# A change to a kernel

A Trainium2 kernel in raw Bass. Each change is traced through the code before it is run; then its result is given, and at the end why.

## The inputs

From the reference program:

~~~python
D_MODEL = 1024
BATCH = 1
SEQ = 256
DEPTH = 2
HEAD_DIM = 64
N_Q_HEADS = 8
N_KV_HEADS = 2
GQA_GROUP = N_Q_HEADS // N_KV_HEADS
ATTN_WIDTH = N_Q_HEADS * HEAD_DIM
KV_WIDTH = N_KV_HEADS * HEAD_DIM
N_CONV_GROUPS = 8
CONV_WIDTH = N_CONV_GROUPS * HEAD_DIM
MIX_WIDTH = ATTN_WIDTH + CONV_WIDTH
CONV_K = 3
WINDOW = 128
BLOCK = 128
D_FF = 2816
NORM_EPS = 1e-6
Q_END = ATTN_WIDTH
K_END = Q_END + KV_WIDTH
V_END = K_END + KV_WIDTH
CB_END = V_END + CONV_WIDTH
CC_END = CB_END + CONV_WIDTH
CH_END = CC_END + CONV_WIDTH
IN_WIDTH = CH_END
DEPTH_2 = 1
N_META = 16
GRID_W = 64
EPS = 1e-6
MLA_HEADS = 8
MLA_NOPE = 128
MLA_ROPE = 64
MLA_V = 128
MLA_Q_RANK = 256
MLA_KV_RANK = 256
MLA_WIDTH = MLA_HEADS * MLA_V
ROPE_BASE = 10000.0
Q_BLOCK = 128
NA_HEADS = 16
NA_HEAD_DIM = 64
NA_WIDTH = NA_HEADS * NA_HEAD_DIM
NA_WIN_R = 8
NA_WIN_C = 16
D_INNER = MLA_WIDTH + NA_WIDTH
IN_SIZES = (MLA_Q_RANK, MLA_KV_RANK, MLA_ROPE, MLA_WIDTH, NA_WIDTH, NA_WIDTH, NA_WIDTH, NA_WIDTH)
def setup_inputs(seed=0):
    out = dict(first_inputs(seed))
    for name, value in second_inputs(seed + 1).items():
        if name != "x":
            out[name + "_2"] = value
    return out
def setup_inputs(seed=0):
    import zlib
    import numpy as np
    out = dict(_drawn_inputs(seed))
    spreads = {}
    factors = {'attn_sink': 4.513,
     'norm_w_2': 6.012,
     'q_lat_norm_w_2': 8.0,
     'kv_lat_norm_w_2': 8.0,
     'mla_qn_w_2': 8.0,
     'mla_qpe_w_2': 8.0,
     'mla_kn_w_2': 8.0,
     'mla_kpe_w_2': 8.0,
     'na_q_norm_w_2': 8.0,
     'na_k_norm_w_2': 8.0,
     'na_meta_bias_2': 3.65}
    for name, (base, spread) in spreads.items():
        noise = np.random.default_rng([zlib.crc32(name.encode()), seed]).standard_normal(out[name].shape)
        drawn = base * np.exp(spread * noise) if base else spread * noise
        out[name] = jnp.asarray(drawn.astype(out[name].dtype))
    for name, factor in factors.items():
        out[name] = (out[name] * factor).astype(out[name].dtype)
    return out
~~~

## The kernel

This version passes the check below. Parts that the changes do not touch are left out, as marked.

~~~python
from contextlib import ExitStack
import numpy as np
import concourse.bass as bass
from concourse import mybir
F32 = mybir.dt.float32
F32R = mybir.dt.float32r
ACT = mybir.ActivationFunctionType
ALU = mybir.AluOpType
AX_X = mybir.AxisListType.X
P = 128
D = 1024
KT = D // P
T = 256
META = 16
TM = T + META
LAYERS = 2
FF = 2816
FT = FF // P
EPS = 1e-6
MASKED = -1e30
HEADS, HD, BLK = 8, 64, 128
QT = HEADS * HD // P
CT = 4
MH, MN, MR = 8, 128, 64
NH = 16
GW, WR, WC = 64, 4, 16
RELR, RELC = 15, 31
SLOTS = 4
LEAD = SLOTS - 1
PT8 = 8 * P
HALF = FT // 2
# ... lines 32 to 34 left out
def slot_uses(pieces, start=0):
# ... lines 36 to 38 left out
        self.pieces, self.start, self.before, self.w8, self.cols = pieces, start, before, w8, cols
# ... lines 40 to 43 left out
def plan_layer():
    phases, before, w8 = {}, [0] * SLOTS, 0
    for name, pieces, start, cols in (
        ("gu1", GU, 0, PT8), ("dn1", DN, 0, PTD), ("qkv", QKV, 0, PT8), ("conv", CONV, QKV % SLOTS, PT8),
        ("wout", WOUT, (QKV + CONV) % SLOTS, PT8), ("gu2", GU, 0, PT8), ("dn2", DN, 0, PTD),
    ):
        phases[name] = Phase(pieces, start, list(before), w8, cols)
        before = [b + u for b, u in zip(before, slot_uses(pieces, start))]
        if cols == PT8:
# ... lines 53 to 76 stand in the diff
G_HEAD = G_SINK + LAYERS * HEADS
HEAD_GAIN = {"kv": 0, "ql": 2, "kn": 4, "qn": 5, "kpe": 6, "qpe": 7, "naq": 8, "nak": 9}
SMALL = G_HEAD + 10
def build(nc, xT, metaT, w8, wd, small, mats, btab, rope, colmask, metabias, relbias, out):
    with ExitStack() as ctx:
        def sem(name):
            return ctx.enter_context(nc.semaphore(name))
        def sb(name, shape, dt=F32, stack=ctx):
            return stack.enter_context(nc.sbuf_tensor(name, shape, dt))
# ... lines 86 to 93 left out
        sg = sb("silu_gate", [P, 2, T])
        g32 = sb("gated_32", [P, 2, T])
# ... lines 96 to 100 left out
        O32 = sb("attn_out", [P, 2, D])
# ... lines 102 to 113 left out
        ident, ones64, rot = mat[:, 0, :], mat[:, 1, :], mat[:, 2, :]
# ... lines 115 to 126 left out
        with ExitStack() as second:
            yhi = sb("y_hi", [P, 16 * T], F32R, second)
            ylo = sb("y_lo", [P, 16 * T], F32R, second)
            kn = sb("k_heads", [P, 8, TM], F32, second)
            qn = sb("q_heads", [P, 8, T], F32, second)
# ... lines 132 to 137 stand in the diff
        bank = [ctx.enter_context(nc.psum_tensor(f"bank{i}", [P, 512], F32)) for i in range(8)]
        SCORE, TRANS, OUT, SUM = 4, 5, 6, 7
        raw_full = [sem(f"raw_full{s}") for s in range(SLOTS)]
        hi_ready = [sem(f"hi_ready{s}") for s in range(SLOTS)]
        lo_ready = [sem(f"lo_ready{s}") for s in range(SLOTS)]
        w_used = [sem(f"w_used{s}") for s in range(SLOTS)]
        x_loaded, c_loaded, b_loaded = sem("x_loaded"), sem("c_loaded"), sem("b_loaded")
        const_set, pad_set = sem("const_set"), sem("pad_set")
        sq_done = [sem(f"sq_done{p}") for p in range(2)]
        sq_used = [sem(f"sq_used{p}") for p in range(2)]
        ln_done, rstd_done = sem("ln_done"), sem("rstd_done")
        h32_done, h_hi, h_lo = sem("h32_done"), sem("h_hi_done"), sem("h_lo_done")
        x_ready = [sem(f"x_ready{p}") for p in range(2)]
        silu_done = [sem(f"silu_done{p}") for p in range(2)]
        g_mul = [sem(f"g_mul{p}") for p in range(2)]
        g_hi = [sem(f"g_hi_done{p}") for p in range(2)]
        g_lo = [sem(f"g_lo_done{p}") for p in range(2)]
        qkv_done = sem("qkv_done")
        cc_done, u_done, y_step = sem("cc_done"), sem("u_done"), sem("y_step")
        m_done, mix_hi, mix_lo = sem("m_done"), sem("mix_hi"), sem("mix_lo")
        sc_done, s_add, mx_done, nm_done = sem("sc_done"), sem("s_add"), sem("mx_done"), sem("nm_done")
        exp_done, den_done, rec_done = sem("exp_done"), sem("den_done"), sem("rec_done")
        tr_done, pt_done, pv_done, o_done = sem("tr_done"), sem("pt_done"), sem("pv_done"), sem("o_done")
        ot_done = sem("ot_done")
        fx_done = sem("fx_done")
        pj_done, pj_taken = sem("pj_done"), sem("pj_taken")
# ... lines 164 to 170 stand in the diff
            ph = PHASES[phase]
            return ph.uses(i, lap) + layer * LAYER_USES[ph.slot(i)]
        def uses2(i):
            return LAYERS * LAYER_USES[i % SLOTS] + i // SLOTS + 1
        def wait_output(eng, outs, n):
            piece = outs[n][2]
            if ends_piece(outs, n):
                eng.wait_ge(w_used[piece % SLOTS], uses2(piece))
            else:
                eng.wait_ge(pj_done, mid_outputs(outs, n))
        C_LOADS = 16 * 6
        @block.sync
        def _(sp):
            sp.dma_start(x[:, :, 0:T], xT).then_inc(x_loaded, 16)
            def load(src, cols, slot, count):
                sp.wait_ge(lo_ready[slot], count - 1)
                sp.dma_start(raw[:, slot, 0:cols], src).then_inc(raw_full[slot], 16)
            def load_phase(name, l, ffn=None):
                ph = PHASES[name]
                def piece(i, j):
# ... lines 191 to 214 left out
        def _(pool):
# ... lines 216 to 232 left out
        def _(act):
# ... lines 234 to 244 left out
            def split_ahead(name, nxt, l, i, j=0, last=True):
                ph, t = PHASES[name], i + LEAD
                if last and t >= ph.pieces:
                    n, t = PHASES[nxt], t - ph.pieces
                    split(n.slot(t), n.cols, uses(nxt, t, l + 1 if nxt == "gu1" else l))
                else:
                    split(ph.slot(t), ph.cols, uses(name, t, l, j))
            def square(p, count, src):
                act.wait_ge(sq_used[p], count - 1)
                act.activation(sq[:, p, 0:src.shape[-1]], src, ACT.Square).then_inc(sq_done[p], 1)
# ... lines 255 to 265 left out
            def gate_up(name, nxt, l, w):
                n11 = l * (2 * HALF) + w * HALF
                act.preload_act_table(ACT.Silu)
                def lap(j, last):
                    for r in range(SLOTS):
# ... lines 271 to 276 left out
                        else:
                            count = n11 + j + 1 + (HALF - 1 if last else 0)
# ... lines 279 to 297 left out
            def qkv(l):
                dst = [q32[:, j, :] for j in range(QT)] + [k32[:], v32[:].rearrange("p t c -> p (t c)")]
                for i in range(QKV):
                    split_ahead("qkv", "conv", l, i)
                    act.wait_ge(w_used[PHASES["qkv"].slot(i)], uses("qkv", i, l))
                    act.activation(dst[i], bank[i % 4][:, 0:T], ACT.Copy).then_inc(qkv_done, 1)
# ... lines 304 to 312 left out
                   .then_inc(exp_done, 1)
            def pt_first(l, h):
                act.wait_ge(tr_done, l * HEADS + h + 1)
# ... lines 316 to 326 stand in the diff
                        act.wait_ge(u_done, l * CT + jj)
                        act.activation(cc32[:], bank[2][:, 0:T], ACT.Copy).then_inc(cc_done, 1)
                    elif kind == 2:
                        act.wait_ge(m_done, l * CT + jj + 1)
                        act.activation(ghi[:, 4 + jj, :], m32[:, jj % 2], ACT.Copy).then_inc(mix_hi, 1)
                for j in range(QT):
                    act.wait_ge(ot_done, l * QT + j + 1)
                    act.activation(ghi[:, j, :], bank[4 + j][:, 0:T], ACT.Copy).then_inc(mix_hi, 1)
            def wout(l, q):
# ... lines 336 to 363 left out
            for k in range(KT):
                act.wait_ge(fx_done, k + 1)
                square(k % 2, 7 * 4 + k // 2 + 1, x[:, k, :])
            norm(7, TM, 6)
# ... lines 368 to 376 stand in the diff
                            c = st["latent"][i]
                            act.wait_ge(h32_done, 7 * KT + c + 1)
# ... lines 379 to 385 stand in the diff
                        m = st["normed"][members[-1]]
                        act.wait_ge(sq_used[m % 2], 32 + m // 2 + 1)
# ... lines 388 to 401 stand in the diff
                act.activation(PT[:, v % 2, 0:2 * BLK], bank[b][:, 0:2 * BLK], ACT.Copy)
                act.activation(PT[0:META, v % 2, 2 * BLK:3 * BLK], bank[b][0:META, 2 * BLK:3 * BLK],
# ... lines 404 to 409 stand in the diff
                        v = v0 + i
                        act.wait_ge(nm_done, LAYERS * HEADS + v + 1)
# ... lines 412 to 437 stand in the diff
                dve.wait_ge(hi_ready[slot], count)
                dve.tensor_tensor(wlo[:, slot, 0:cols], raw[:, slot, 0:cols],
                                  whi[:, slot, 0:cols].bitcast(F32), ALU.subtract).then_inc(lo_ready[slot], 1)
            def split_ahead(name, nxt, l, i, j=0, last=True):
                ph, t = PHASES[name], i + LEAD
                if last and t >= ph.pieces:
                    n, t = PHASES[nxt], t - ph.pieces
                    split(n.slot(t), n.cols, uses(nxt, t, l + 1 if nxt == "gu1" else l))
                else:
                    split(ph.slot(t), ph.cols, uses(name, t, l, j))
# ... lines 448 to 460 left out
            def gate_up(name, nxt, l, w):
                n11 = l * (2 * HALF) + w * HALF
                def lap(j, last):
                    for r in range(SLOTS):
# ... lines 465 to 467 left out
                        if r % 2:
                            count = n11 + j + 1 + (HALF - 1 if last else 0)
# ... lines 470 to 526 left out
            def conv(l):
                for i in range(CONV):
# ... lines 529 to 531 left out
                    slot, count = PHASES["conv"].slot(i), uses("conv", i, l)
# ... lines 533 to 563 left out
            def wout(l, q):
# ... lines 565 to 590 left out
            for k in range(KT):
                dve.scalar_tensor_tensor(out=x[:, k, 0:T], in0=x[:, k, 0:T], scalar=sml[:, 6 * KT + k:6 * KT + k + 1],
                                         in1=rs[:, 0, 0:T], op0=ALU.mult, op1=ALU.mult).then_inc(fx_done, 1)
            dve.wait_ge(fx_done, KT)
            norm(7, TM, 6)
            def split2(piece):
                if piece < SECOND:
                    split(piece % SLOTS, PT8, uses2(piece))
            def normed_dst(kind, k, c):
                if kind in latw:
                    return h32[:, c, 0:TOKENS[kind]]
# ... lines 602 to 610 stand in the diff
                        dve.wait_ge(rot_done, c + 1)
                        if c > 0:
                            dve.wait_ge(rope_done, c)
                        dve.tensor_tensor(Pr[:, 0, 0:nt], bank[SCORE][:, 0:nt], rop[:, 1, 0:nt], ALU.mult)
                        dve.tensor_tensor(Pr[:, 1, 0:nt], S[:, c % 2, 0:nt], rop[:, 0, 0:nt], ALU.mult)\
# ... lines 616 to 622 stand in the diff
                            c = st["latent"][i]
                            off, wid = latw[kind]
                            dve.wait_ge(h_hi, 7 * KT + c + 1)
# ... lines 626 to 632 stand in the diff
                            kind, k, _ = outs[i]
                            c = st["latent"].get(i, st["ropes"].get(i))
                            if i in st["ropes"] and c >= 2:
# ... lines 636 to 638 left out
                            ins = dve.scalar_tensor_tensor(
                                out=normed_dst(kind, k, c), in0=bank[i % 4][:, 0:nt], scalar=sml[:, gain:gain + 1],
                                in1=rs[:, g % 2, 0:nt], op0=ALU.mult, op1=ALU.mult)
                            if kind in latw:
# ... lines 643 to 658 stand in the diff
                dve.tensor_scalar(dst, bank[4 + v % 2][:, 0:width], rec[:, v % 32:v % 32 + 1], None, ALU.mult)\
# ... lines 660 to 665 stand in the diff
                        c = v % 32
                        dve.wait_ge(sc_done, LAYERS * HEADS + v + 1)
                        if mla:
                            dve.reduce_max(mx[:, c:c + 1], bank[v % 2][:, 0:TM], AX_X).then_inc(mx_done, 1)
                        else:
                            if t == 0:
                                dve.wait_ge(rel_ready, h + 1)
                            if i >= 2:
                                dve.wait_ge(exp_done, LAYERS * HEADS + v - 1)
                            dve.scalar_tensor_tensor(
                                out=S[:, v % 2, 0:T], in0=bank[v % 2][:, 0:T], scalar=HD ** -0.5,
                                in1=rel[:, h % 2, 2 - 2 * t:6 - 2 * t, :].rearrange("p r c -> p (r c)"),
                                op0=ALU.mult, op1=ALU.add).then_inc(s_add, 1)
                            dve.scalar_tensor_tensor(
                                out=S[:, v % 2, T:TM], in0=bank[v % 2][:, T:TM], scalar=HD ** -0.5,
                                in1=metab[:, h, :], op0=ALU.mult, op1=ALU.add).then_inc(s_add, 1)
                            dve.wait_ge(s_add, LAYERS * HEADS + 2 * (i + 1))
                            dve.reduce_max(mx[:, c:c + 1], S[:, v % 2, 0:TM], AX_X).then_inc(mx_done, 1)
                        dve.wait_ge(mx_done, LAYERS * HEADS + v + 1)
                        dve.tensor_scalar(nm[:, c:c + 1], mx[:, c:c + 1], -(MLA_SCALE if mla else 1.0), None,
                                          ALU.mult).then_inc(nm_done, 1)
                    if i >= 1 and i <= units:
                        v = v0 + i - 1
                        denominators(LAYERS * HEADS + v, v % 32, v % 32 + 1, False)
# ... lines 690 to 720 stand in the diff
                h, lo = whi[:, slot, t * P:(t + 1) * P], wlo[:, slot, t * P:(t + 1) * P]
                pe.matmul(o, h, xh, start=first, stop=False)
                pe.matmul(o, h, xl, start=False, stop=False)
                return pe.matmul(o, lo, xh, start=False, stop=last)
            def hcols(k, n=T):
                return hhi[:, k * TM:k * TM + n], hlo[:, k * TM:k * TM + n]
            def tile8(o, slot, n=T):
                for k in range(KT):
                    mm = product(o, slot, k, *hcols(k, n), k == 0, k == KT - 1)
                mm.then_inc(w_used[slot], 1)
            def first_pair(o0, o1, slot0, slot1, q):
# ... lines 732 to 735 left out
                a.then_inc(w_used[slot0], 1)
# ... lines 737 to 756 left out
            def down(name, l, w, q):
                n11 = l * (2 * HALF) + w * HALF
                def lap(j, first):
                    for r in range(SLOTS):
                        p, half = r // 2, r % 2
# ... lines 762 to 766 left out
                        for k in range(HALF):
                            f = half * HALF + k
                            mm = product(bank[p][:, 0:T], r, k, ghi[:, f, :], glo[:, f, :], f == 0, f == FT - 1)
# ... lines 770 to 824 left out
            def conv(l):
# ... lines 826 to 840 left out
                for j in range(QT):
                    for t in range(2):
                        tr = pe.transpose(bank[4 + j][:, t * P:(t + 1) * P], O32[:, t, j * P:(j + 1) * P], ident)
                    tr.then_inc(ot_done, 1)
            order = list(range(QT, QT + CT)) + list(range(QT))
            def wout(l, q):
# ... lines 847 to 858 left out
                for o in range(2, KT):
# ... lines 860 to 862 left out
                    for k in range(KT):
                        mm = product(bank[o % 2][:, 0:T], slot, k, ghi[:, k, :], glo[:, k, :], k == 0, k == KT - 1)
# ... lines 865 to 881 left out
            for k in range(KT):
                if k == 0:
                    pe.wait_ge(rstd_done, 7)
                sum_squares(k % 2, 7 * 4 + k // 2 + 1, k == 0, k == KT - 1, TM)
            def begin(piece):
                pe.wait_ge(lo_ready[piece % SLOTS], uses2(piece))
            def run(outs, n):
# ... lines 889 to 895 stand in the diff
                    for i in range(KT):
                        mm = product(o[:, 0:TOKENS[kind]], slot, i, *hcols(i, TOKENS[kind]), i == 0, i == KT - 1)
                elif kind in ("kn", "qn", "qpe"):
# ... lines 899 to 901 left out
                    if k == 0:
                        pe.wait_ge(pj_taken, 2 if kind == "kn" else 5)
                    for i in range(2):
                        c = src + i * wid
                        mm = product(o[:, 0:TOKENS[kind]], slot, 2 * (k % 4) + i, yhi[:, c:c + wid],
                                     ylo[:, c:c + wid], i == 0, i == 1)
                elif kind == "uv":
                    tt = k % 3
# ... lines 910 to 913 left out
                    for i in range(2):
# ... lines 915 to 918 left out
                        mm = pe.matmul(o[:], yhi[:, c:c + P], wl, start=False, stop=i == 1)
                else:
                    tt = k % 3
                    def values(kp_, tile):
# ... lines 923 to 929 stand in the diff
                            mm = pe.matmul(b[:], hhi[:, c:c + P], wl, start=False, stop=kp_ == 3 and i == 1)
                        return mm
                    if tt == 0:
                        for kp_ in range(3):
                            begin(piece - 3 + kp_)
                            for tile in range(3):
                                mm = values(kp_, tile)
                            mm.then_inc(w_used[(piece - 3 + kp_) % SLOTS], 1)
                        begin(piece)
                    mm = values(3, tt)
                mm.then_inc(w_used[slot] if last else pj_done, 1)
            def sums_of(outs, st, n):
                g = st["done_at"].get(n)
                if g is not None:
                    kind = outs[st["groups"][g][0]][0]
                    lhs = ones64 if NORM_WIDTH[kind] == 64 else ones[:]
                    if g - st["g0"] >= 2:
                        pe.wait_ge(rstd_done, 8 + g - 1)
                    for a, i in enumerate(st["groups"][g]):
                        m = st["normed"][i]
# ... lines 950 to 966 stand in the diff
                        if c >= 1:
# ... lines 968 to 973 stand in the diff
                o, pr = bank[2 + v % 2], Pr[:, v % 2]
                pe.transpose(o[:, 0:BLK], pr[:, 0:BLK], ident)
                pe.transpose(o[:, BLK:2 * BLK], pr[:, BLK:2 * BLK], ident)
                pe.transpose(o[0:META, 2 * BLK:3 * BLK], pr[:, 2 * BLK:TM], ident).then_inc(tr_done, 1)
            def values_of(v, h, width):
                pe.wait_ge(pt_done, LAYERS * HEADS + v + 1)
                pe.wait_ge(o_done, LAYERS * HEADS + v - 1)
                o, pt = bank[4 + v % 2][:, 0:width], PT[:, v % 2]
                c = slice(h * width, (h + 1) * width)
                pe.matmul(o, pt[:, 0:BLK], V[:, 0, c], start=True, stop=False)
# ... lines 984 to 989 stand in the diff
                        v, h, t = v0 + i, i // 2, i % 2
                        if i >= 2:
                            if mla:
                                pe.wait_ge(exp_done, LAYERS * HEADS + v - 1)
                            else:
                                pe.wait_ge(s_add, LAYERS * HEADS + 2 * (i - 1))
# ... lines 996 to 999 left out
                            pe.matmul(o, qp[r:r + MR, h // 2, tok], kp[r:r + MR, :], start=False, stop=True)\
                              .then_inc(sc_done, 1)
                        else:
# ... lines 1003 to 1050 stand in the diff
    before = 0 if outs is MLA else sum(not ends_piece(MLA, i) for i in range(len(MLA)))
    return before + sum(not ends_piece(outs, i) for i in range(n + 1))
def structure(outs, n0, g0, m0, base):
    st = {"n0": n0, "g0": g0, "groups": {}, "done_at": {}, "normed": {}, "latent": {}, "ropes": {}, "pieces": {}}
    g, seen = g0, base
    for n, (kind, k, piece) in enumerate(outs):
        st["pieces"][n] = list(range(seen, piece + 1))
        seen = piece + 1
        if kind in NORM_WIDTH:
            st["normed"][n] = m0 + len(st["normed"])
            if kind in ("kv", "ql"):
                st["latent"][n] = len(st["latent"])
            if kind in ("kpe", "qpe"):
                st["ropes"][n] = len(st["ropes"])
            st["groups"].setdefault(g, []).append(n)
            if kind not in ("kv", "ql") or k == 1:
                st["done_at"][n] = g
                g += 1
# ... lines 1069 to 1075 stand in the diff
    return w.reshape(k // P, P, n // P, P).transpose(0, 2, 1, 3)
def by_output(w):
    t = tiles(w)
    kt, nt = t.shape[:2]
    t = t.transpose(1, 0, 2, 3).reshape(nt * (kt // 8), 8, P, P)
    return t.transpose(0, 2, 1, 3).reshape(-1, P, PT8)
def short_k(w):
    t = tiles(w).transpose(1, 0, 2, 3)
    return t.reshape(-1, 8, P, P).transpose(0, 2, 1, 3).reshape(-1, P, PT8)
def by_columns(w):
    k, n = w.shape
    t = w.reshape(k // (2 * P), 2, P, n // 512, 512).transpose(3, 0, 2, 1, 4)
    return t.reshape(-1, P, PT8)
def kernel(**inputs):
# ... lines 1090 to 1094 left out
    pieces, downs = [], []
# ... lines 1096 to 1110 left out
        ffn("ffn2")
    w = a["w_in_2"][0]
    cut = np.cumsum([0, 256, 256, MR, D, D, D, D, D])
# ... lines 1114 to 1124 stand in the diff
    def twice(v):
        return np.concatenate([v, v])[:, None]
    norms = [a[n][l] for l in range(LAYERS) for n in ("ffn1_norm", "mix_norm", "ffn2_norm")]
    norms += [a["final_norm"], a["norm_w_2"][0]]
    conv = a["conv_w"].reshape(LAYERS, 3, CT, P).transpose(3, 0, 2, 1).reshape(P, -1)
# ... lines 1130 to 1170 left out
~~~

## The check

Each version is built for the chip and then run in the instruction-level simulator with its race detector on. The run must end, and the outputs must be finite and agree with the reference within bounds. A version can fail by a data race, a semaphore race, a deadlock, NaN or inf, wrong values, a read of memory that it has not written, or a refusal by the build. The simulator fills memory that was never written with NaN and refuses most reads of bytes that still belong to an earlier tile.

## Change 1, to the kernel above

~~~diff
--- before.py
+++ after.py
@@ -53,24 +53,29 @@
             w8 += pieces
     return phases, before
 PHASES, LAYER_USES = plan_layer()
-MLA_PIECES = 2 + 1 + 2 + 2 + 2 + 2 + 1
+MLA_PIECES = 2 + 1 + 2 + 2 + 2 + 2 + 1 + 8
 NA_PIECES = 24
-SECOND = MLA_PIECES + 8 + NA_PIECES + 8 + 16
+FILL = 8 + 8
+FILL0 = MLA_PIECES + NA_PIECES
+SECOND = FILL0 + FILL + 8
 def mla_outputs():
-    outs = [("kv", 0, 0), ("kv", 1, 1), ("kpe", 0, 2), ("ql", 0, 3), ("ql", 1, 4)]
-    outs += [("kn", h, 5 + h // 4) for h in range(MH)]
-    outs += [("uv", 3 * c + t, 7 + c) for c in range(2) for t in range(3)]
-    outs += [("qn", h, 9 + h // 4) for h in range(MH)]
-    outs += [("qpe", j, 11) for j in range(MH // 2)]
+    outs, piece = [], 0
+    for kinds in ([("kv", 0)], [("kv", 1)], [("kpe", 0)], [("ql", 0)], [("ql", 1)],
+                  [("uv", t) for t in range(3)], [("kn", h) for h in range(4)], [("kn", h) for h in range(4, 8)],
+                  [("uv", 3 + t) for t in range(3)], [("qn", h) for h in range(4)], [("qn", h) for h in range(4, 8)],
+                  [("qpe", j) for j in range(MH // 2)], *([("gate", j)] for j in range(8))):
+        outs += [(kind, k, piece) for kind, k in kinds]
+        piece += 1
     return outs
 def na_outputs():
-    base = MLA_PIECES + 8
+    base = MLA_PIECES
     outs = [("naq", j, base + j) for j in range(8)]
     outs += [("nak", j, base + 8 + j) for j in range(8)]
     outs += [("nav", 3 * c + t, base + 16 + 4 * c + 3) for c in range(2) for t in range(3)]
     return outs
+LAG = 2
 NORM_WIDTH = {"kv": 256, "kpe": 64, "ql": 256, "kn": 128, "qn": 128, "qpe": 64, "naq": 64, "nak": 64}
-TOKENS = {"kv": TM, "kpe": TM, "ql": T, "kn": TM, "qn": T, "qpe": T, "naq": T, "nak": TM}
+TOKENS = {"kv": TM, "kpe": TM, "ql": T, "kn": TM, "qn": T, "qpe": T, "naq": T, "nak": TM, "gate": T}
 G_NORM = 0
 G_CONV = G_NORM + 8 * KT
 G_SINK = G_CONV + LAYERS * CT * 3
@@ -132,6 +137,7 @@
             qp = sb("q_rope", [P, MH // 2, T], F32, second)
             V = sb("v_heads", [P, 3, D], F32, second)
             kp = sb("k_rope", [P, TM], F32, second)
+            sgate = sb("silu_all", [P, 8, T], F32, second)
             rel = sb("rel_bias", [P, 2, 6, GW], F32, second)
         QL0 = 2 * TM + P - META
         latw = {"kv": (0, TM), "ql": (QL0, T)}
@@ -164,7 +170,9 @@
         rot_done, rt_done, rope_done = sem("rot_done"), sem("rt_done"), sem("rope_done")
         rel_loaded = [sem(f"rel_loaded{p}") for p in range(2)]
         rel_ready = sem("rel_ready")
-        gs_done, y_done, y_hi, y_lo = sem("gs_done"), sem("y_done"), sem("y_hi_done"), sem("y_lo_done")
+        th_done = sem("th_done")
+        fill_taken = sem("fill_taken")
+        y_done, y_hi, y_lo = sem("y_done"), sem("y_hi_done"), sem("y_lo_done")
         res_done, stored = sem("res_done"), sem("stored")
         block = ctx.enter_context(nc.Block())
         def uses(phase, i, layer, lap=0):
@@ -316,11 +324,11 @@
                 act.activation(PT[:, h % 2], bank[TRANS][:, 0:3 * BLK], ACT.Copy).then_inc(pt_done, 1)
             def conv(l):
                 for i in range(CONV):
+                    split_ahead("conv", "wout", l, i)
                     if 0 <= i - 3 < HEADS:
                         pt_first(l, i - 3)
                     if 0 <= i - 1 < HEADS:
                         exp_first(l, i - 1)
-                    split_ahead("conv", "wout", l, i)
                     jj, kind = i // 3, i % 3
                     if kind == 0:
                         act.wait_ge(w_used[PHASES["conv"].slot(i)], uses("conv", i, l))
@@ -368,9 +376,21 @@
             def split2(piece):
                 if piece < SECOND:
                     split(piece % SLOTS, PT8, uses2(piece))
+            def gate_tanh(j, b):
+                if 2 <= j < 8:
+                    act.wait_ge(pj_taken, len(MLA) - 8 + j - 1)
+                elif j >= 10:
+                    act.wait_ge(fill_taken, j - 9)
+                act.activation(sg[:, j % 2], b[:, 0:T], ACT.Tanh, scale=0.5).then_inc(th_done, 1)
+            def y_high(y):
+                act.wait_ge(y_done, y + 1)
+                act.activation(yhi[:, y * T:(y + 1) * T], g32[:, y % 2], ACT.Copy).then_inc(y_hi, 1)
             def projections(outs, st):
-                for n in range(len(outs) + 3):
-                    g = st["done_at"].get(n - 2)
+                for n in range(len(outs) + 4):
+                    pieces = st["pieces"].get(n, [])
+                    for piece in pieces if len(pieces) == 1 else []:
+                        split2(piece + LEAD)
+                    g = st["done_at"].get(n - LAG - 1)
                     if g is not None and outs[st["groups"][g][0]][0] in latw:
                         for i in st["groups"][g]:
                             kind, k, _ = outs[i]
@@ -379,7 +399,8 @@
                             off, wid = latw[kind]
                             act.activation(yhi[:, off + k * wid:off + (k + 1) * wid], h32[:, c, 0:wid],
                                            ACT.Copy).then_inc(h_hi, 1)
-                    g = st["done_at"].get(n - 1)
+                    i = n - LAG
+                    g = st["done_at"].get(i)
                     if g is not None:
                         members = st["groups"][g]
                         kind = outs[members[0]][0]
@@ -388,14 +409,19 @@
                         if g - st["g0"] >= 2:
                             act.wait_ge(pj_taken, st["n0"] + st["groups"][g - 2][-1] + 1)
                         rstd(bank[6 + g % 2][:, 0:TOKENS[kind]], g % 2, NORM_WIDTH[kind], TOKENS[kind], 8 + g + 1)
-                    if n < len(outs):
-                        for piece in st["pieces"][n]:
-                            split2(piece + LEAD)
-                        if n in st["normed"]:
-                            kind = outs[n][0]
-                            m = st["normed"][n]
-                            wait_output(act, outs, n)
-                            square(m % 2, 32 + m // 2 + 1, bank[n % 4][:, 0:TOKENS[kind]])
+                    if 0 <= i < len(outs) and outs[i][0] == "gate":
+                        if outs[i][1] == 0:
+                            act.preload_act_table_set("exp_and_others")
+                        wait_output(act, outs, i)
+                        gate_tanh(outs[i][1], bank[i % 4])
+                    if n in st["normed"]:
+                        m = st["normed"][n]
+                        wait_output(act, outs, n)
+                        square(m % 2, 32 + m // 2 + 1, bank[n % 4][:, 0:TOKENS[outs[n][0]]])
+                    if outs is NA and 0 <= n - 2 < 8:
+                        y_high(n - 2)
+                    for piece in pieces if len(pieces) > 1 else []:
+                        split2(piece + LEAD)
             def probs_T(v):
                 act.wait_ge(tr_done, LAYERS * HEADS + v + 1)
                 b = 2 + v % 2
@@ -404,6 +430,7 @@
                                ACT.Copy).then_inc(pt_done, 1)
             def attention(v0, units, scale, from_psum):
                 for i in range(units + 2):
+                    m = i // 2
                     if i >= 2:
                         probs_T(v0 + i - 2)
                     if i < units:
@@ -412,26 +439,21 @@
                         src = bank[v % 2][:, 0:TM] if from_psum else S[:, v % 2, 0:TM]
                         act.activation(Pr[:, v % 2, 0:TM], src, ACT.Exp, bias=nm[:, v % 32:v % 32 + 1], scale=scale,
                                        accum_out=sums[:, v % 32:v % 32 + 1]).then_inc(exp_done, 1)
-            def gates(piece0, y0):
-                act.preload_act_table(ACT.Silu)
-                for j in range(8):
-                    y = y0 + j
-                    split2(piece0 + j + LEAD)
-                    act.wait_ge(w_used[(piece0 + j) % SLOTS], uses2(piece0 + j))
-                    if y >= 2:
-                        act.wait_ge(y_done, y - 1)
-                    act.activation(sg[:, j % 2], bank[j % 4][:, 0:T], ACT.Silu).then_inc(gs_done, 1)
-                    act.wait_ge(y_done, y + 1)
-                    act.activation(yhi[:, y * T:(y + 1) * T], g32[:, j % 2], ACT.Copy).then_inc(y_hi, 1)
+                    if not from_psum and i % 2 == 0 and m < FILL:
+                        split2(FILL0 + m + LEAD)
+                    if not from_psum and i % 2 and m < 8:
+                        act.wait_ge(w_used[(FILL0 + m) % SLOTS], uses2(FILL0 + m))
+                        gate_tanh(8 + m, bank[6 + m % 2])
             projections(MLA, ST_MLA)
             attention(0, 2 * MH, MLA_SCALE, True)
-            gates(MLA_PIECES, 0)
             act.preload_act_table_set("natural_log_exp_and_others")
             projections(NA, ST_NA)
+            act.preload_act_table_set("exp_and_others")
             attention(2 * MH, 2 * NH, 1.0, False)
-            gates(MLA_PIECES + 8 + NA_PIECES, 8)
-            for i in range(SECOND - 16, SECOND):
-                split2(i + LEAD)
+            for i in range(8):
+                y_high(8 + i)
+            for piece in range(FILL0 + FILL, SECOND):
+                split2(piece + LEAD)
         @block.vector
         def _(dve):
             def split(slot, cols, count):
@@ -602,9 +624,26 @@
                 if kind in ("kpe", "qpe"):
                     return S[:, c % 2, 0:TOKENS[kind]]
                 return {"kn": kn, "nak": kn, "qn": qn, "naq": qn}[kind][:, k, :]
+            def silu(count, j, b, taken):
+                dve.wait_ge(th_done, count + 1)
+                dve.scalar_tensor_tensor(out=sgate[:, j], in0=sg[:, count % 2], scalar=1.0, in1=b[:, 0:T],
+                                         op0=ALU.add, op1=ALU.mult).then_inc(taken, 1)
+            def y_product(y, b):
+                dve.wait_ge(ot_done, LAYERS * QT + y + 1)
+                if y >= 2:
+                    dve.wait_ge(y_lo, y - 1)
+                dve.scalar_tensor_tensor(out=g32[:, y % 2], in0=b[:, 0:T], scalar=0.5, in1=sgate[:, y % 8],
+                                         op0=ALU.mult, op1=ALU.mult).then_inc(y_done, 1)
+            def y_low(y):
+                dve.wait_ge(y_hi, y + 1)
+                dve.tensor_tensor(ylo[:, y * T:(y + 1) * T], g32[:, y % 2],
+                                  yhi[:, y * T:(y + 1) * T].bitcast(F32), ALU.subtract).then_inc(y_lo, 1)
             def projections(outs, st):
-                for n in range(len(outs) + 4):
-                    i = n - 3
+                for n in range(len(outs) + LAG + 3):
+                    pieces = st["pieces"].get(n, [])
+                    for piece in pieces if len(pieces) == 1 else []:
+                        split2(piece + LEAD)
+                    i = n - LAG - 2
                     if i in st["ropes"]:
                         c, nt = st["ropes"][i], TOKENS[outs[i][0]]
                         dst = kp[:] if outs[i][0] == "kpe" else qp[:, outs[i][1], :]
@@ -616,7 +655,7 @@
                            .then_inc(rt_done, 1)
                         dve.wait_ge(rt_done, c + 1)
                         dve.tensor_tensor(dst, Pr[:, 0, 0:nt], Pr[:, 1, 0:nt], ALU.add).then_inc(rope_done, 1)
-                    g = st["done_at"].get(n - 2)
+                    g = st["done_at"].get(n - LAG - 1)
                     if g is not None and outs[st["groups"][g][0]][0] in latw:
                         for i in st["groups"][g]:
                             kind, k, _ = outs[i]
@@ -626,7 +665,7 @@
                             dve.tensor_tensor(ylo[:, off + k * wid:off + (k + 1) * wid], h32[:, c, 0:wid],
                                               yhi[:, off + k * wid:off + (k + 1) * wid].bitcast(F32), ALU.subtract)\
                                .then_inc(pj_taken, 1)
-                    g = st["done_at"].get(n - 1)
+                    g = st["done_at"].get(n - LAG)
                     if g is not None:
                         dve.wait_ge(rstd_done, 8 + g + 1)
                         for i in st["groups"][g]:
@@ -643,16 +682,23 @@
                                 ins.then_inc(h32_done, 1)
                             else:
                                 ins.then_inc(pj_taken, 1)
-                    if n < len(outs):
-                        for piece in st["pieces"][n]:
-                            split2(piece + LEAD)
-                        kind, k, _ = outs[n]
+                    i = n - LAG
+                    if 0 <= i < len(outs):
+                        kind, k, _ = outs[i]
                         if kind in ("uv", "nav"):
                             c, tt = divmod(k, 3)
                             np_ = P if tt < 2 else META
-                            wait_output(dve, outs, n)
-                            dve.tensor_copy(V[0:np_, tt, c * 512:(c + 1) * 512], bank[n % 4][0:np_, :])\
+                            wait_output(dve, outs, i)
+                            dve.tensor_copy(V[0:np_, tt, c * 512:(c + 1) * 512], bank[out_bank(outs, i)][0:np_, :])\
                                .then_inc(pj_taken, 1)
+                        if kind == "gate":
+                            silu(k, k, bank[i % 4], pj_taken)
+                    if outs is NA and 0 <= n - 3 < 8:
+                        y_low(n - 3)
+                    if outs is NA and 0 <= n - 1 < 8:
+                        y_product(n - 1, bank[4 + (n - 1) % 2])
+                    for piece in pieces if len(pieces) > 1 else []:
+                        split2(piece + LEAD)
             def out_second(v, width, dst):
                 dve.wait_ge(pv_done, LAYERS * HEADS + v + 1)
                 dve.wait_ge(rec_done, LAYERS * HEADS + v + 1)
@@ -660,6 +706,7 @@
                    .then_inc(o_done, 1)
             def attention(v0, units, width, mla):
                 for i in range(units + 2):
+                    m = i // 2
                     if i < units:
                         v = v0 + i
                         h, t = i // 2, i % 2
@@ -690,31 +737,32 @@
                     if i >= 2:
                         h, t = (i - 2) // 2, (i - 2) % 2
                         out_second(v0 + i - 2, width, O32[:, t, h * width:(h + 1) * width])
-            def gates(piece0, y0):
-                for j in range(8):
-                    y = y0 + j
-                    split2(piece0 + j + LEAD)
-                    dve.wait_ge(gs_done, y + 1)
-                    dve.wait_ge(ot_done, LAYERS * QT + y + 1)
-                    dve.tensor_tensor(g32[:, j % 2], bank[4 + j % 2][:, 0:T], sg[:, j % 2], ALU.mult)\
-                       .then_inc(y_done, 1)
-                    dve.wait_ge(y_hi, y + 1)
-                    dve.tensor_tensor(ylo[:, y * T:(y + 1) * T], g32[:, j % 2],
-                                      yhi[:, y * T:(y + 1) * T].bitcast(F32), ALU.subtract).then_inc(y_lo, 1)
+                    if not mla and i % 2 == 0 and m < FILL:
+                        split2(FILL0 + m + LEAD)
+                    if not mla and i % 2 and m < FILL:
+                        if m < 8:
+                            silu(8 + m, m, bank[6 + m % 2], fill_taken)
+                        else:
+                            piece, o = FILL0 + m, m - 8
+                            dve.wait_ge(w_used[piece % SLOTS], uses2(piece))
+                            dve.tensor_tensor(x[:, o, 0:T], bank[6 + m % 2][:, 0:T], x[:, o, 0:T], ALU.add)\
+                               .then_inc(fill_taken, 1)
             projections(MLA, ST_MLA)
             attention(0, 2 * MH, P, True)
-            gates(MLA_PIECES, 0)
             projections(NA, ST_NA)
             attention(2 * MH, 2 * NH, HD, False)
-            gates(MLA_PIECES + 8 + NA_PIECES, 8)
-            for i in range(16):
-                piece = SECOND - 16 + i
+            for i in range(9):
+                if i >= 1:
+                    y_low(8 + i - 1)
+                if i < 8:
+                    y_product(8 + i, bank[2 + i % 4])
+            for o in range(8):
+                piece = FILL0 + FILL + o
                 split2(piece + LEAD)
-                if i % 2:
-                    o = i // 2
-                    dve.wait_ge(w_used[piece % SLOTS], uses2(piece))
-                    dve.tensor_tensor(x[:, o, 0:T], bank[o % 2][:, 0:T], x[:, o, 0:T], ALU.add)\
-                       .then_inc(res_done, 1)
+                dve.wait_ge(w_used[piece % SLOTS], uses2(piece))
+                dve.wait_ge(fill_taken, FILL)
+                dve.tensor_tensor(x[:, o, 0:T], bank[(0, 1, 6, 7)[o % 4]][:, 0:T], x[:, o, 0:T], ALU.add)\
+                   .then_inc(res_done, 1)
         @block.tensor
         def _(pe):
             def product(o, slot, t, xh, xl, first, last, n=P):
@@ -889,7 +937,7 @@
                 kind, k, piece = outs[n]
                 slot, last = piece % SLOTS, ends_piece(outs, n)
                 o = bank[n % 4]
-                if kind in ("kv", "kpe", "ql", "naq", "nak"):
+                if kind in ("kv", "kpe", "ql", "naq", "nak", "gate"):
                     begin(piece)
                     if piece == 0:
                         pe.wait_ge(h_lo, 7 * KT)
@@ -923,7 +971,7 @@
                         s = (piece - 3 + kp_) % SLOTS
                         for i in range(2):
                             c = (2 * kp_ + i) * TM + tile * P
-                            b = bank[(n - tt + tile) % 4]
+                            b = bank[out_bank(outs, n - tt + tile)]
                             wh, wl = whi[:, s, i * 512:(i + 1) * 512], wlo[:, s, i * 512:(i + 1) * 512]
                             pe.matmul(b[:], hhi[:, c:c + P], wh, start=kp_ + i == 0, stop=False)
                             pe.matmul(b[:], hlo[:, c:c + P], wh, start=False, stop=False)
@@ -950,17 +998,16 @@
                         sum_squares(m % 2, 32 + m // 2 + 1, a == 0, i == st["groups"][g][-1], TOKENS[kind],
                                     6 + g % 2, lhs)
             def projections(outs, st):
-                for n in range(len(outs) + 3):
-                    if n < len(outs) and outs[n][0] == "nav":
-                        sums_of(outs, st, n - 1)
+                for n in range(len(outs) + LAG + 2):
+                    nav = n < len(outs) and outs[n][0] == "nav"
                     if n < len(outs):
-                        ahead = 2 if outs[n][0] == "nav" and outs[n][1] % 3 == 0 else 0
-                        if n + ahead >= 4:
-                            pe.wait_ge(pj_taken, st["n0"] + n + ahead - 3)
+                        if nav and outs[n][1] == 0:
+                            pe.wait_ge(y_done, 8)
+                        if n >= 4:
+                            pe.wait_ge(pj_taken, st["n0"] + n - 3)
                         run(outs, n)
-                    if n >= len(outs) or outs[n][0] != "nav":
-                        sums_of(outs, st, n - 1)
-                    i = n - 2
+                    sums_of(outs, st, n - LAG)
+                    i = n - LAG - 1
                     if i in st["ropes"]:
                         c, nt = st["ropes"][i], TOKENS[outs[i][0]]
                         pe.wait_ge(pj_taken, st["n0"] + i + 1)
@@ -968,6 +1015,16 @@
                             pe.wait_ge(rt_done, c)
                         pe.matmul(bank[SCORE][:, 0:nt], rot, S[:, c % 2, 0:nt], start=True, stop=True)\
                           .then_inc(rot_done, 1)
+                    if outs is NA and n < 8:
+                        if n == 0:
+                            pe.wait_ge(o_done, LAYERS * HEADS + 2 * MH)
+                        if n >= 2:
+                            pe.wait_ge(y_done, n - 1)
+                        feature_major(bank[4 + n % 2], n)
+            def feature_major(b, j):
+                for t in range(2):
+                    tr = pe.transpose(b[:, t * P:(t + 1) * P], O32[:, t, j * P:(j + 1) * P], ident)
+                tr.then_inc(ot_done, 1)
             def transposes(v):
                 pe.wait_ge(exp_done, LAYERS * HEADS + v + 1)
                 pe.wait_ge(pt_done, LAYERS * HEADS + v - 1)
@@ -984,6 +1041,19 @@
                 pe.matmul(o, pt[:, BLK:2 * BLK], V[:, 1, c], start=False, stop=False)
                 pe.matmul(o, pt[0:META, 2 * BLK:3 * BLK], V[0:META, 2, c], start=False, stop=True)\
                   .then_inc(pv_done, 1)
+            def fill(m, half):
+                piece = FILL0 + m
+                if half == 0:
+                    begin(piece)
+                    if m >= 2:
+                        pe.wait_ge(fill_taken, m - 1)
+                    if m == 8:
+                        pe.wait_ge(y_lo, 8)
+                for k in range(4 * half, 4 * half + 4):
+                    xh, xl = hcols(k) if m < 8 else (yhi[:, k * T:(k + 1) * T], ylo[:, k * T:(k + 1) * T])
+                    mm = product(bank[6 + m % 2][:, 0:T], piece % SLOTS, k, xh, xl, k == 0, k == KT - 1)
+                if half:
+                    mm.then_inc(w_used[piece % SLOTS], 1)
             def attention(v0, units, width, mla):
                 for i in range(units + 3):
                     if i < units:
@@ -1003,48 +1073,49 @@
                             r = h % 2 * HD
                             pe.matmul(o, qn[r:r + HD, h // 2, tok], kn[r:r + HD, h // 2, :], start=True, stop=True)\
                               .then_inc(sc_done, 1)
+                    if not mla and i // 2 < FILL:
+                        fill(i // 2, i % 2)
                     if 1 <= i <= units:
                         transposes(v0 + i - 1)
                     if 2 <= i <= units + 1:
                         values_of(v0 + i - 2, (i - 2) // 2, width)
-            def gates(piece0, y0):
-                for j in range(8):
-                    y, slot = y0 + j, (piece0 + j) % SLOTS
-                    begin(piece0 + j)
-                    if j >= 4:
-                        pe.wait_ge(gs_done, y - 3)
-                    tile8(bank[j % 4][:, 0:T], slot)
-                    if j == 0:
-                        pe.wait_ge(o_done, LAYERS * HEADS + 2 * MH + (2 * NH if y0 else 0))
-                    if j >= 2:
-                        pe.wait_ge(y_done, y - 1)
-                    for t in range(2):
-                        tr = pe.transpose(bank[4 + j % 2][:, t * P:(t + 1) * P], O32[:, t, j * P:(j + 1) * P], ident)
-                    tr.then_inc(ot_done, 1)
+            def y_tiles(o, slot, y0):
+                for k in range(KT):
+                    y = slice((y0 + k) * T, (y0 + k + 1) * T)
+                    mm = product(o, slot, k, yhi[:, y], ylo[:, y], k == 0, k == KT - 1)
+                mm.then_inc(w_used[slot], 1)
             projections(MLA, ST_MLA)
             pe.wait_ge(rope_done, 1 + MH // 2)
             pe.wait_ge(pj_taken, len(MLA))
             attention(0, 2 * MH, P, True)
-            gates(MLA_PIECES, 0)
-            pe.wait_ge(gs_done, 8)
             projections(NA, ST_NA)
             pe.wait_ge(pj_taken, len(MLA) + len(NA))
             pe.wait_ge(y_done, 8)
             attention(2 * MH, 2 * NH, HD, False)
-            gates(MLA_PIECES + 8 + NA_PIECES, 8)
-            pe.wait_ge(gs_done, 16)
-            for i in range(16):
-                piece, o, half = SECOND - 16 + i, i // 2, i % 2
+            pe.wait_ge(o_done, LAYERS * HEADS + 2 * MH + 2 * NH)
+            for j in range(4):
+                feature_major(bank[2 + j], j)
+            for piece in (FILL0 + FILL, FILL0 + FILL + 1):
                 begin(piece)
-                if half == 0 and o >= 2:
-                    pe.wait_ge(res_done, o - 1)
-                for k in range(KT):
-                    y = half * KT + k
-                    if o == 0:
-                        pe.wait_ge(y_lo, y + 1)
-                    mm = product(bank[o % 2][:, 0:T], piece % SLOTS, k, yhi[:, y * T:(y + 1) * T],
-                                 ylo[:, y * T:(y + 1) * T], y == 0, y == 2 * KT - 1)
-                mm.then_inc(w_used[piece % SLOTS], 1)
+            pe.wait_ge(fill_taken, FILL)
+            for k in range(KT):
+                if k < 4:
+                    pe.wait_ge(y_done, 8 + k + 1)
+                    feature_major(bank[2 + k], 4 + k)
+                pe.wait_ge(y_lo, 8 + k + 1)
+                for o in range(2):
+                    slot, y = (FILL0 + FILL + o) % SLOTS, slice((8 + k) * T, (9 + k) * T)
+                    mm = product(bank[o][:, 0:T], slot, k, yhi[:, y], ylo[:, y], k == 0, k == KT - 1)
+                    if k == KT - 1:
+                        mm.then_inc(w_used[slot], 1)
+            for o in range(2, 8):
+                piece = FILL0 + FILL + o
+                begin(piece)
+                if o >= 4:
+                    pe.wait_ge(res_done, o - 3)
+                y_tiles(bank[(0, 1, 6, 7)[o % 4]][:, 0:T], piece % SLOTS, 8)
+def out_bank(outs, n):
+    return (4, 5, 0, 1, 2, 3)[outs[n][1]] if outs[n][0] == "nav" else n % 4
 def ends_piece(outs, n):
     return n + 1 == len(outs) or outs[n + 1][2] != outs[n][2]
 def mid_outputs(outs, n):
@@ -1069,7 +1140,7 @@
     return st
 MLA, NA = mla_outputs(), na_outputs()
 ST_MLA = structure(MLA, 0, 0, 0, 0)
-ST_NA = structure(NA, len(MLA), len(ST_MLA["groups"]), len(ST_MLA["normed"]), MLA_PIECES + 8)
+ST_NA = structure(NA, len(MLA), len(ST_MLA["groups"]), len(ST_MLA["normed"]), MLA_PIECES)
 MLA_SCALE = float(np.float32((MN + MR) ** -0.5))
 def tiles(w):
     k, n = w.shape
@@ -1114,11 +1185,17 @@
     qlat, kvlat, kpe, gmla, naq, nak, nav, gna = (w[:, cut[i]:cut[i + 1]] for i in range(8))
     ukv = a["w_ukv_2"][0].reshape(256, MH, 2, P)
     uq = a["w_uq_2"][0].reshape(256, MH, MN + MR)
-    pieces += [by_output(kvlat), by_output(np.concatenate([kpe, kpe], 1)), by_output(qlat),
-               short_k(ukv[:, :, 0].reshape(256, -1)), by_columns(ukv[:, :, 1].reshape(256, -1)),
-               short_k(uq[:, :, 0:MN].reshape(256, -1)), short_k(uq[:, :, MN:].reshape(256, -1)),
-               by_output(gmla), by_output(naq), by_output(nak), by_columns(nav), by_output(gna),
-               by_output(a["w_out_2"][0])]
+    kinds = {"kv": by_output(kvlat), "kpe": by_output(np.concatenate([kpe, kpe], 1)), "ql": by_output(qlat),
+             "kn": short_k(ukv[:, :, 0].reshape(256, -1)), "uv": by_columns(ukv[:, :, 1].reshape(256, -1)),
+             "qn": short_k(uq[:, :, 0:MN].reshape(256, -1)), "qpe": short_k(uq[:, :, MN:].reshape(256, -1)),
+             "gate": by_output(gmla)}
+    taken = dict.fromkeys(kinds, 0)
+    for n, (kind, _, _) in enumerate(MLA):
+        if ends_piece(MLA, n):
+            pieces.append(kinds[kind][taken[kind]:taken[kind] + 1])
+            taken[kind] += 1
+    wo2 = by_output(a["w_out_2"][0])
+    pieces += [by_output(naq), by_output(nak), by_columns(nav), by_output(gna), wo2[0::2], wo2[1::2]]
     w8, wd = np.concatenate(pieces, 0), np.concatenate(downs, 0)
     def cols(v):
         return v.reshape(-1, P).T
~~~

### Trace

1. The diff in order.
- Constants: MLA_PIECES 12→20, FILL = 16, FILL0 = 44, SECOND = 68. `mla_outputs` is reordered (the first half of uv before kn, eight "gate" outputs last). NA base is 20, LAG = 2, and TOKENS gains gate.
- Buffers and semaphores: `sgate` [P, 8, T] F32 in SBUF. `gs_done` goes, `th_done` and `fill_taken` come.
- ACT: `split_ahead` moves first in `conv`. `gate_tanh` and `y_high` are new, `projections` is re-lagged, and multi-piece splits move to the end of a trip. Fill work enters `attention`.
- DVE: `silu`, `y_product`, `y_low`, with the same re-lagging and late multi-piece splits. The final sums into x are split in two.
- PE: `sums_of(n - LAG)` always follows `run`. The early call for nav goes. Also new are `out_bank`, `feature_major` (banks 4/5, later 2..5), `fill` (banks 6/7) and `y_tiles`.
- Host: piece order follows MLA, and w_out is cut into even and odd pieces.

2. Piece numbers. MLA outputs: kv 0,1; kpe 2; ql 3,4; uv 5-7 (piece 5); kn 8-15 (pieces 6,7); uv 16-18 (8); qn 19-26 (9,10); qpe 27-30 (11); gates 31-38 (12-19). That is 39 outputs and 20 pieces. SECOND was 12+8+24+8+16 = 68 and still is 68. Host order gives gates after qpe, then naq, nak, nav, gna, even and odd w_out, which matches.

3. Is uv now issued before the kv latents exist? Its own lines are partly left out, but PE waits `pj_taken >= n - 3`, which is 2 at n=5. DVE trip 4 does the kv `ylo` subtractions (pj 1, 2) after `h_hi`, then kpe (3). The value 2 therefore means both kv latents are ready. The ql latents give 4 and 5 in trip 7, ahead of uv0 at 6. `if n >= 4: pe.wait_ge(pj_taken, ...)` closes it.

4. First trips for a cycle. ACT trip 2 squares kpe (m=2) and waits for m=0 to be consumed, which is `sums_of(1)` in PE trip 3. PE `run(3)` needs only piece 3, split in trip 0. ACT trip 4 does split2(7), latent copies and rstd of output 2, then squares output 4. PE `run(4)` needs pj 1, which precedes the kpe work on DVE. No cycle appears.

5. A middle rope trip. PE trip 31 runs gate 0 (pj 28, given in DVE trip 29), then the rope for output 28 waits `rt_done` 2 from DVE trip 31. That trip first does split2(15), which needs piece 11, used at output 30. It proceeds.

6. Gates. `gate_tanh(j)` waits `pj_taken` 30+j, the count at which output 29+j (gate j-2) has been taken, so `sg[:, j % 2]` is free. DVE reads the bank only after `th_done`, so ACT and DVE do not meet in it. (tanh(b/2)+1)·b times 0.5 is silu. The table preload comes in trip 33, after the last rstd in trip 32. The operands are one PSUM input plus SBUF ones, which is legal on VectorE.

7. y during NA. PE waits `y_done >= n - 1` before reusing bank 4+n%2. DVE trip n does y_low(n-3), then y_product(n-1), whose wait is y_lo >= n-2, already met. ACT y_high(n-2) follows y_product(n-2) from DVE trip n-1. These three chain without a loop.

8. nav banks. `out_bank` gives 4,5,0 then 1,2,3. At n=16, pj covers outputs 0..12, so bank 0 is free, and `y_done >= 8` frees 4 and 5. At n=19, pj covers 0..15, so 1,2,3 are free. The bank reuse is sound.

9. nav splits against nav sums. NA pieces are naq 20-27, nak 28-35, nav 39 and 43. With `seen` starting at 20, trip 15 has pieces [35] and trip 16 has [36, 37, 38, 39].
- Who splits piece 39? `split2(piece + LEAD)` with piece 36, hence in trip 16 only. Trip 15 splits 38.
- Since `len(pieces) > 1`, ACT and DVE run that split at the end of trip 16.

10. What does ACT wait for earlier in trip 16? i = n - LAG = 14 (nak 6), whose group exists. `m = st["normed"][members[-1]]` is 25 + 14 = 39 (25 normed outputs in MLA: 2+1+2+8+8+4). ACT then executes `act.wait_ge(sq_used[m % 2], 32 + m // 2 + 1)`, that is sq_used[1] >= 52. The baseline before the second part is 32 (28 + 4), and odd m = 1..39 add 20. So 52 is reached only by the sum of m=39 itself.

11. Who produces that increment? Only `sums_of(outs, st, n - LAG)` in PE trip 16, which stands after `run(outs, n)`. The old code had `if nav: sums_of(outs, st, n - 1)` before `run`; the new code has no such call. Trip 15 sums output 13.

12. Can `run(16)` finish without ACT's late split? It has tt = 0: it begins 36, 37, 38, then executes `begin(piece)` with piece 39, which is `pe.wait_ge(lo_ready[39 % 4], uses2(39))`. `lo_ready[3]` reaches that value only from DVE's split2(39), which waits `hi_ready[3]` from ACT's split2(39). ACT's instruction stands behind the wait of step 10. DVE's split also stands behind `dve.wait_ge(rstd_done, 8 + g + 1)` for output 14.
- The circle is: PE in begin(39) → ACT/DVE split2(39) → ACT wait for the sum of output 14 → PE `sums_of(14)`, after begin(39).
- PE issues in program order, and each wait stops its own queue. No other instruction raises either count, so every schedule stops here.

13. Remaining places, briefly. At i = 2m fill piece FILL0 + m + LEAD is split, before its use, and `fill` waits `fill_taken` m-1 for bank 6+m%2. `sg` for j >= 10 waits j-9, which is correct. Final products use banks 0, 1, 6, 7, with `fill_taken` 16 and `res_done` o-3 guarding them. `sgate` adds 8 KiB per partition; the total cannot be formed from the printed lines. PE's side of the mixer's `conv` is left out, so the moved `split_ahead` there is not judged.

14. Weighing. The reordering, banks and gate arithmetic hold where printed. The one certain fault is in NA trip 16: the late multi-piece split on ACT and DVE together with the late `sums_of` on PE. No data race or stale read was found ahead of it; an overflow of SBUF stays a small possibility. The forecast is that the kernel stops with PE waiting on `lo_ready[3]`, ACT on `sq_used[1]` and DVE on `rstd_done`.

Verdict before the run: it deadlocks (chance of passing: 4 in 100).

### Result

The version deadlocked.

~~~text
DeadlockException: Deadlock detected!
simulate(): machine quiescent with 29 timeline(s) still parked — deadlock:
  core 0 I-2205: parked on SemWait { wait: SyncWait { sync_type: semaphore, id: 124, ant_name: Some("sq_used1"), wait_mode: sem_ge_imm, wait_value: Some(52), wait_reg: None }, receive_overhead_ns: 4 }
  core 0 I-3984: parked on SemWait { wait: SyncWait { sync_type: semaphore, id: 126, ant_name: Some("rstd_done"), wait_mode: sem_ge_imm, wait_value: Some(46), wait_reg: None }, receive_overhead_ns: 7 }
  core 0 I-590: parked on SemWait { wait: SyncWait { sync_type: semaphore, id: 148, ant_name: Some("s_add"), wait_mode: sem_ge_imm, wait_value: Some(20), wait_reg: None }, receive_overhead_ns: 8 }
[cut]
~~~

## Trying a fix

Steps 10 to 12 found this: `sq_used1` at 52 and `rstd_done` at 46 are the ACT and DVE waits for output 14. The s_add line stands apart from the circle; the message is cut. For nav trips, `sums_of` must come before `run`.

~~~diff
--- before.py
+++ after.py
@@ -1001,4 +1001,6 @@
                 for n in range(len(outs) + LAG + 2):
                     nav = n < len(outs) and outs[n][0] == "nav"
+                    if nav:
+                        sums_of(outs, st, n - LAG)
                     if n < len(outs):
                         if nav and outs[n][1] == 0:
@@ -1007,5 +1009,6 @@
                             pe.wait_ge(pj_taken, st["n0"] + n - 3)
                         run(outs, n)
-                    sums_of(outs, st, n - LAG)
+                    if not nav:
+                        sums_of(outs, st, n - LAG)
                     i = n - LAG - 1
                     if i in st["ropes"]:
~~~

The square of output 14 comes from ACT trip 14, so its sum can precede `run(16)`. ACT and DVE then reach split2(39). At trip 19 only the copy of output 17 precedes split2(43), so no new circle forms. Each sum is still issued once, and no space is added. The main risk is a fault hidden later, in fill or the final sums; the printed waits there recount correctly. Chance of passing: 88 in 100.

The patched version passed the check.

The run confirms that summing output 14 before `run(16)` opens the circle, and that the later waits hold in the simulator; the patched version was not run on a chip. The patch cures the fault. It gives up the late sums on nav trips: output 15 is also summed before `run(17)`, which the circle did not require. Splitting piece 39 on ACT and DVE ahead of their waits for output 14 is another place to mend.

## Why change 1 failed

The deciding rule is in the code: each queue's waits stand in program order, and no other instruction raises the counts that close the circle. Before change 1, ACT and DVE also handled a finished group before their splits, but PE called `sums_of(outs, st, n - 1)` ahead of a nav `run`, and that order protected these lines. A chip would hang too (not run); the Trainium skill's page on debugging hangs names unsatisfiable semaphore waits as a usual cause.

The trace in hindsight. The forecast was right. Steps 9 to 12 decided it and hold. The PE wait on `lo_ready[3]` in step 14 is not in the printed part of the message, so that link rests on the code.

The patched version settles step 13's doubts about SBUF space and the moved `split_ahead` as far as the check goes; those rested on left-out lines. Step 3 noted that the uv lines are partly left out.

To carry over. When a change moves weight splits later in a trip, or moves sums after the matmul, take the trips that need several pieces and check that no split which the matmul needs stands behind a wait which only an instruction after that matmul on PE can meet.
